# A change to a kernel

A Trainium2 kernel in Tile. Each change is traced through the code before it is run; then its result is given, and at the end why.

## The reference

~~~python
import math
import jax, jax.numpy as jnp
from jax import lax
import numpy as np
D_MODEL = 1024
BATCH = 1
SEQ = 512
DEPTH = 1
D_MIX = D_MODEL
D_RNN = D_MIX // 2
RNN_BLOCKS = 8
RNN_BW = D_RNN // RNN_BLOCKS
CONV_W = 4
RG_C = 8.0
D_ATT = D_MIX - D_RNN
HEAD_DIM = 64
N_HEADS = D_ATT // HEAD_DIM
Q_BLOCK = 128
D_FF = 2816
N_IN = 2 * D_RNN + 3 * D_ATT
EPS = 1e-6
kernel_name = "hybrid_rglru_stickbreaking_macaron"
def _rms_norm(x, g):
    xf = x.astype(jnp.float32)
    r = lax.rsqrt(jnp.mean(xf * xf, axis=-1, keepdims=True) + EPS)
    return (xf * r * g.astype(jnp.float32)).astype(x.dtype)
def _swiglu(x, w_gate, w_up, w_down):
    return (jax.nn.silu(x @ w_gate) * (x @ w_up)) @ w_down
def _lin_combine(left, right):
    a1, b1 = left
    a2, b2 = right
    return a1 * a2, a2 * b1 + b2
def _rg_lru_group(xr, gate, conv_w, conv_b, w_a, b_a, w_x, b_x, lam):
    bsz, seq, _ = xr.shape
    kern = conv_w.astype(xr.dtype)[:, None, :]
    xc = lax.conv_general_dilated(
        xr, kern, window_strides=(1,), padding=[(CONV_W - 1, 0)],
        dimension_numbers=("NWC", "WIO", "NWC"), feature_group_count=D_RNN,
    ) + conv_b
    xb = xc.reshape(bsz, seq, RNN_BLOCKS, RNN_BW)
    r = jax.nn.sigmoid(jnp.einsum("bsnc,ncd->bsnd", xb, w_a).reshape(bsz, seq, D_RNN) + b_a)
    i = jax.nn.sigmoid(jnp.einsum("bsnc,ncd->bsnd", xb, w_x).reshape(bsz, seq, D_RNN) + b_x)
    log_a = RG_C * r.astype(jnp.float32) * jax.nn.log_sigmoid(lam.astype(jnp.float32))
    a = jnp.exp(log_a)
    mult = jnp.sqrt(-jnp.expm1(2.0 * log_a))
    b = mult * (i * xc).astype(jnp.float32)
    _, h = lax.associative_scan(_lin_combine, (a, b), axis=1)
    return h.astype(xr.dtype) * jax.nn.gelu(gate)
def _stick_breaking(q, k, v):
    seq = q.shape[2]
    k_pos = jnp.arange(seq)
    kf = k.astype(jnp.float32)
    vf = v.astype(jnp.float32)
    def block(i):
        start = i * Q_BLOCK
        qb = lax.dynamic_slice_in_dim(q, start, Q_BLOCK, axis=2).astype(jnp.float32)
        z = jnp.einsum("bhqd,bhkd->bhqk", qb, kf)
        q_pos = start + jnp.arange(Q_BLOCK)
        causal = k_pos[None, :] < q_pos[:, None]
        log_beta = jax.nn.log_sigmoid(z)
        log_1m = jnp.where(causal, jax.nn.log_sigmoid(-z), 0.0)
        tail = lax.cumsum(log_1m, axis=log_1m.ndim - 1, reverse=True) - log_1m
        w = jnp.where(causal, jnp.exp(log_beta + tail), 0.0)
        return jnp.einsum("bhqk,bhkd->bhqd", w, vf)
    out = lax.map(block, jnp.arange(seq // Q_BLOCK))
    nb, bsz, nh, qb, dh = out.shape
    out = jnp.transpose(out, (1, 0, 3, 2, 4)).reshape(bsz, seq, nh * dh)
    return out.astype(q.dtype)
def setup_inputs(seed: int = 0) -> dict:
    key = jax.random.key(seed)
    ks = jax.random.split(key, 24)
    f32 = jnp.float32
    def nrm(k, shape, scale):
        return jax.random.normal(k, shape, f32) * scale
    def gain(k, n):
        return 1.0 + 0.02 * jax.random.normal(k, (DEPTH, n), f32)
    a_base = jax.random.uniform(ks[13], (DEPTH, D_RNN), f32, 0.9, 0.999)
    s = a_base ** (1.0 / RG_C)
    rg_lambda = jnp.log(s) - jnp.log1p(-s)
    return {
        "x": nrm(ks[0], (BATCH, SEQ, D_MODEL), 1.0),
        "ffn1_norm": gain(ks[1], D_MODEL),
        "ffn1_w_gate": nrm(ks[2], (DEPTH, D_MODEL, D_FF), D_MODEL ** -0.5),
        "ffn1_w_up": nrm(ks[3], (DEPTH, D_MODEL, D_FF), D_MODEL ** -0.5),
        "ffn1_w_down": nrm(ks[4], (DEPTH, D_FF, D_MODEL), D_FF ** -0.5),
        "mix_norm": gain(ks[5], D_MODEL),
        "w_in": nrm(ks[6], (DEPTH, D_MODEL, N_IN), D_MODEL ** -0.5),
        "conv_w": nrm(ks[7], (DEPTH, CONV_W, D_RNN), CONV_W ** -0.5),
        "conv_b": nrm(ks[8], (DEPTH, D_RNN), 0.01),
        "rg_w_a": nrm(ks[9], (DEPTH, RNN_BLOCKS, RNN_BW, RNN_BW), RNN_BW ** -0.5),
        "rg_b_a": nrm(ks[10], (DEPTH, D_RNN), 0.01),
        "rg_w_x": nrm(ks[11], (DEPTH, RNN_BLOCKS, RNN_BW, RNN_BW), RNN_BW ** -0.5),
        "rg_b_x": nrm(ks[12], (DEPTH, D_RNN), 0.01),
        "rg_lambda": rg_lambda,
        "q_norm": gain(ks[14], HEAD_DIM),
        "k_norm": gain(ks[15], HEAD_DIM),
        "rnn_out_norm": gain(ks[16], D_RNN),
        "attn_out_norm": gain(ks[17], D_ATT),
        "w_out": nrm(ks[18], (DEPTH, D_MIX, D_MODEL), D_MIX ** -0.5),
        "ffn2_norm": gain(ks[19], D_MODEL),
        "ffn2_w_gate": nrm(ks[20], (DEPTH, D_MODEL, D_FF), D_MODEL ** -0.5),
        "ffn2_w_up": nrm(ks[21], (DEPTH, D_MODEL, D_FF), D_MODEL ** -0.5),
        "ffn2_w_down": nrm(ks[22], (DEPTH, D_FF, D_MODEL), D_FF ** -0.5),
    }
def reference(x, ffn1_norm, ffn1_w_gate, ffn1_w_up, ffn1_w_down, mix_norm, w_in,
              conv_w, conv_b, rg_w_a, rg_b_a, rg_w_x, rg_b_x, rg_lambda,
              q_norm, k_norm, rnn_out_norm, attn_out_norm, w_out,
              ffn2_norm, ffn2_w_gate, ffn2_w_up, ffn2_w_down):
    bsz, seq, _ = x.shape
    scale = 1.0 / math.sqrt(HEAD_DIM)
    for l in range(DEPTH):
        x = x + 0.5 * _swiglu(_rms_norm(x, ffn1_norm[l]), ffn1_w_gate[l], ffn1_w_up[l], ffn1_w_down[l])
        h = _rms_norm(x, mix_norm[l])
        proj = h @ w_in[l]
        xr, gate, q, k, v = jnp.split(
            proj, [D_RNN, 2 * D_RNN, 2 * D_RNN + D_ATT, 2 * D_RNN + 2 * D_ATT], axis=-1)
        y_rnn = _rg_lru_group(xr, gate, conv_w[l], conv_b[l], rg_w_a[l], rg_b_a[l],
                              rg_w_x[l], rg_b_x[l], rg_lambda[l])
        def heads(t):
            return jnp.transpose(t.reshape(bsz, seq, N_HEADS, HEAD_DIM), (0, 2, 1, 3))
        qh = _rms_norm(heads(q), q_norm[l]) * scale
        kh = _rms_norm(heads(k), k_norm[l])
        y_att = _stick_breaking(qh, kh, heads(v))
        y = jnp.concatenate([_rms_norm(y_rnn, rnn_out_norm[l]),
                             _rms_norm(y_att, attn_out_norm[l])], axis=-1)
        x = x + y @ w_out[l]
        x = x + 0.5 * _swiglu(_rms_norm(x, ffn2_norm[l]), ffn2_w_gate[l], ffn2_w_up[l], ffn2_w_down[l])
    return x
_drawn_inputs = setup_inputs
def setup_inputs(seed=0):
    import zlib
    import numpy as np
    out = dict(_drawn_inputs(seed))
    spreads = {}
    factors = {'ffn1_norm': 5.355,
     'mix_norm': 2.892,
     'rg_b_a': 64.0,
     'rg_b_x': 64.0,
     'q_norm': 8.0,
     'k_norm': 8.0,
     'rnn_out_norm': 133.124,
     'attn_out_norm': 137.052,
     'ffn2_norm': 30.559,
     'conv_b': 6.765}
    for name, (base, spread) in spreads.items():
        noise = np.random.default_rng([zlib.crc32(name.encode()), seed]).standard_normal(out[name].shape)
        drawn = base * np.exp(spread * noise) if base else spread * noise
        out[name] = __import__('jax').numpy.asarray(drawn.astype(out[name].dtype))
    for name, factor in factors.items():
        out[name] = (out[name] * factor).astype(out[name].dtype)
    return out
~~~

## The kernel

This version passes the check below. Parts that the changes do not touch are left out, as marked.

~~~python
from contextlib import ExitStack, nullcontext
import concourse.bass as bass
import concourse.tile as tile
from concourse import mybir
from concourse.masks import make_identity
from concourse._compat import with_exitstack
F32 = mybir.dt.float32
F32R = mybir.dt.float32r
BF16 = mybir.dt.bfloat16
AF = mybir.ActivationFunctionType
ALU = mybir.AluOpType
PSUM = bass.MemoryType.PSUM
P = 128
T = 512
D = 1024
KD = D // P
DFF = 2816
NF = DFF // P
DR = 512
NJ = DR // P
NB = T // P
HD = 64
NH = 8
EPS = 1e-6
RG_C = 8.0
PLAIN = 6
CHUNKS = [6, 6, 6, 4]
TH = T // 2
WARM = 9
STEPS = "ZFZFZWZFWZWFZWZPWZFWZWZPWZFWZWPWFCWFPCCSCR"
C_G1, C_GM, C_G2 = 0, 8, 16
C_CW, C_CB, C_BA, C_BX, C_LAM = 24, 40, 44, 48, 52
C_RN, C_AN, C_QN, C_KN = 56, 60, 64, 65
NVEC = 66
@with_exitstack
def hybrid_layer_kernel(
    ctx: ExitStack,
    tc: tile.TileContext,
    xT: bass.AP,
    vecs: bass.AP,
    wg1: bass.AP,
    wu1: bass.AP,
    wd1: bass.AP,
    w_rg: bass.AP,
    w_qkv: bass.AP,
    w_gate: bass.AP,
    w_out: bass.AP,
    wg2: bass.AP,
    wu2: bass.AP,
    wd2: bass.AP,
    out: bass.AP,
):
    nc = tc.nc
    const = ctx.enter_context(tc.tile_pool(name="const", bufs=1))
    wpool = ctx.enter_context(tc.tile_pool(name="wpool", bufs=3))
    xpool = ctx.enter_context(tc.tile_pool(name="xpool", bufs=1))
    stat = ctx.enter_context(tc.tile_pool(name="stat", bufs=2))
    banks = {}
    def psum(name, **tags):
        if banks:
            banks.pop("stack").close()
        banks["stack"] = ExitStack()
        banks["pool"] = banks["stack"].enter_context(
            tc.tile_pool(name=f"ps_{name}", bufs=1, space=PSUM, reuse_waits="tile")
        )
        banks["tags"] = tags
    def f32(ap):
        return ap.bitcast(F32)
    def bank(name, tag="b"):
        return banks["pool"].tile([P, T], F32, tag=tag, name=name, bufs=banks["tags"][tag])
    mhalf = const.tile([P, 8], F32, tag="mhalf", name="mhalf")
    nc.vector.memset(mhalf, -0.5)
    vec = const.tile([P, NVEC], F32, tag="vec", name="vec")
    nc.scalar.dma_start(vec, vecs)
    warm = const.tile([P, 8], F32, tag="warm", name="warm")
    nc.scalar.activation(warm, mhalf, AF.Sigmoid)
    ones = const.tile([P, P], F32, tag="ones", name="ones")
    nc.vector.memset(ones, 1.0)
    ident = const.tile([P, P], F32, tag="ident", name="ident")
    make_identity(nc, ident)
    fut = const.tile([P, P], F32, tag="fut", name="fut")
    nc.vector.memset(fut, 0.0)
    nc.gpsimd.affine_select(
        out=fut, in_=fut, pattern=[[-1, P]], compare_op=ALU.is_gt, fill=-1e30, base=0, channel_multiplier=1
    )
    halves_b = []
    for src, n in ((ident, "ident_b"), (fut, "fut_b")):
        t = const.tile([P, 2, P], BF16, tag=n, name=n)
        for half in range(2):
            for to in range(2):
                nc.vector.tensor_copy(t[to * HD : (to + 1) * HD, half, :], src[half * HD : (half + 1) * HD, :])
        halves_b.append(t)
    ident_b, fut_b = halves_b
    x = [xpool.tile([P, T], F32, tag=f"x{k}", name=f"x{k}") for k in range(KD)]
    def weights(src, name, n=KD * P, rows=1):
        raw = wpool.tile([P, n], F32, tag="wr", name=f"r_{name}")
        nc.sync.dma_start(raw if rows == 1 else raw.rearrange("p (k m) -> p k m", k=rows), src)
        return parts(raw, name, n)
    def parts(raw, name, n):
        hi = wpool.tile([P, n], F32R, tag="wh", name=f"h_{name}", bufs=4)
        nc.scalar.copy(hi, raw)
        lo = wpool.tile([P, n], F32R, tag="wl", name=f"l_{name}", bufs=4)
        nc.vector.tensor_sub(lo, raw, f32(hi))
        return hi, lo
    def weights_early(*args):
        with tc.high_priority(offset=200):
            return weights(*args)
    def mm3(out_, wh, wl, ah, al, start, stop):
        nc.tensor.matmul(out_, wh, ah, start=start, stop=False)
        nc.tensor.matmul(out_, wh, al, start=False, stop=False)
        return nc.tensor.matmul(out_, wl, ah, start=False, stop=stop)
    class Normed:
        def __init__(self, name):
            self.name = name
            self.h, self.l = {}, {}
            self.acc = None
        def add(self, xk, gain, j):
            n = self.name
            h = xpool.tile([P, T], F32R, tag="xh", name=f"xh_{n}{j}", bufs=8)
            high = nc.scalar.activation(h, xk, AF.Copy, scale=gain)
            l = xpool.tile([P, T], F32R, tag="xl", name=f"xl_{n}{j}", bufs=8)
            nc.vector.scalar_tensor_tensor(
                l, xk, gain, f32(h), op0=ALU.mult, op1=ALU.subtract
            )
            self.h[j], self.l[j] = h, l
            return high
        def square(self, xk, j, engine=None):
            n = self.name
            if self.acc is None:
                self.acc = stat.tile([P, T], F32, tag="sqa", name=f"sqa_{n}", bufs=1)
                nc.scalar.activation(self.acc, xk, AF.Square)
            else:
                sq = stat.tile([P, T], F32, tag="sq", name=f"sq_{n}{j}")
                nc.scalar.activation(sq, xk, AF.Square)
                (engine or nc.gpsimd).tensor_add(self.acc, self.acc, sq)
        def rsqrt(self, dim, tag="y"):
            n = self.name
            pt = self.pt = bank(f"pst_{n}", tag)
            for b in range(NB):
# ... lines 140 to 146 left out
            m = stat.tile([P, NB], F32, tag="m", name=f"m_{n}")
# ... lines 148 to 150 left out
            r = stat.tile([P, NB], F32, tag="r", name=f"r_{n}")
            nc.gpsimd.tensor_tensor(r, m, mhalf[:, 0:NB], op=ALU.pow)
            self.r = r
        def spread(self, same=False):
            n, r = self.name, self.r
            pt = self.pt if same else bank(f"psr_{n}", "y")
            for b in range(NB):
                self.spreading = nc.tensor.transpose(
                    pt[:, b * P : (b + 1) * P], r[:, b : b + 1].to_broadcast([P, P]), ident
                )
            rb = stat.tile([P, T], F32, tag="rb", name=f"rb_{n}", bufs=1)
            nc.scalar.copy(rb, pt)
            self.rb = rb
    B11, B21, B22, T1, T2, T3, T4 = range(7)
    def ffn(name, xn, wg, wu, wd, first, done):
        def products(f, between=None, tag="b"):
            n = f"{name}{f}"
            c = f % 2 * KD * P
# ... lines 169 to 173 left out
            if f == 0:
                order = [(e, k) for k in range(KD) for e in each]
            for i, ((pt, wh, wl), k) in enumerate(order):
                s = slice(k * P, (k + 1) * P)
                mm3(pt, wh[:, s], wl[:, s], xn.h[k], xn.l[k], k == 0, k == KD - 1)
                if between and i == KD - 1:
                    between()
            return pg, pu
        if first:
            ahead = first()
            ahead.append(products(len(ahead), tag="y"))
        else:
            ahead = [products(0), products(1)]
            xn.rsqrt(D)
            ahead.append(products(len(ahead), xn.spread, "y"))
        rb = xn.rb
        with tc.tile_pool(name=f"ffn_{name}", bufs=1, reuse_waits="tile") as fp:
            def flat(ap):
                return ap.rearrange("p c t -> p (c t)")
            def pair_tiles(p):
                n = f"{name}{p}"
                g = fp.tile([P, 4, TH], F32, tag="g", name=f"gg{n}", bufs=2)
                u = fp.tile([P, 4, TH], F32, tag="u", name=f"uu{n}")
                return g, u
            def split(u, p, i):
                n = f"{name}{p}"
                h = fp.tile([P, 2, T], F32R, tag=f"hh{i}", name=f"hh{n}")
                l = fp.tile([P, 2, T], F32R, tag=f"hl{i}", name=f"hl{n}")
                for t in range(2):
                    src = flat(u[:, 2 * t : 2 * t + 2, :])
                    nc.scalar.copy(h[:, t, :], src)
                    nc.vector.tensor_sub(l[:, t, :], src, f32(h[:, t, :]))
                return [(h[:, t, :], l[:, t, :]) for t in range(2)]
            def plain(p, i):
                g, u = pair_tiles(p)
                for t in range(2):
                    f = 2 * p + t
                    if f == len(ahead):
                        ahead.append(products(f))
                    gg, uu = flat(g[:, 2 * t : 2 * t + 2, :]), flat(u[:, 2 * t : 2 * t + 2, :])
                    pg, pu = ahead[f]
                    nc.vector.tensor_mul(gg, pg, rb)
                    nc.scalar.activation(gg, gg, AF.Silu)
                    nc.vector.tensor_mul(uu, pu, rb)
                    last = nc.vector.tensor_mul(uu, uu, gg)
                    if f < PLAIN - 2:
                        plain.last = last
                return split(u, p, i)
            held = {}
            def operands():
                extra = [6]
                def tiles(n):
                    if extra[0]:
                        extra[0] -= 1
                        i = extra[0]
                        return [fp.tile([P, 2, TH], F32R, tag=f"x{c}{i}", name=f"x{c}_{n}") for c in "hl"]
                    return [
                        xpool.tile([P, 2, TH], F32R, tag=f"x{c}", name=f"x{c}_{n}", bufs=8) for c in "hl"
                    ]
                for k in range(KD // 2):
                    n = f"s{name}{k}"
                    b = fp.tile([P, 8, TH], F32, tag="b", name=f"b{n}")
                    for kk, o in ((2 * k, b[:, 0:2, :][:, ::-1, :]), (2 * k + 1, b[:, 2:4, :])):
                        h, l = (f32(p[kk]).rearrange("p (c t) -> p c t", c=2) for p in (xn.h, xn.l))
                        nc.vector.tensor_add(o, h, l)
                        nc.vector.tensor_mul(o, o, rb.rearrange("p (c t) -> p c t", c=2))
                    nc.vector.tensor_sub(
                        b[:, 4:8:2, :], b[:, 1:4:2, :], b[:, 0:1, :].to_broadcast([P, 2, TH])
                    )
                    for o, t, m in ((5, 4, 3), (7, 5, 2)):
                        nc.vector.scalar_tensor_tensor(
                            b[:, o, :], b[:, t, :], -1.0, b[:, m, :], op0=ALU.mult, op1=ALU.subtract
                        )
                    for s in (B11, B22, T2, T4):
                        if s == T4 and k % 2:
                            h, l, o = *operands.last, 1
                        else:
                            h, l = tiles(f"{n}_{s}")
                            o = 0
                        w = 1 if s == T4 else 2
                        if w == 1:
                            operands.last = h, l
                        src = b[:, s + 1 : s + 1 + w, :]
                        nc.scalar.copy(h[:, o : o + w, :], src)
                        nc.vector.tensor_sub(l[:, o : o + w, :], src, f32(h[:, o : o + w, :]))
                        for i in range(w):
                            held[k, s + i] = h[:, o + i, :], l[:, o + i, :]
            def matrix(w, c, p):
                n = f"{c}{name}{p}"
                q = 4 * P
                raw = fp.tile([P, 4, q], F32, tag="raw", name=f"r{n}", bufs=3)
                nc.sync.dma_start(raw, w[p].rearrange("p (s w) -> p s w", s=4))
                sums = fp.tile([P, 3, q], F32, tag="sums", name=f"s{n}", bufs=2)
                with tc.issue_after(plain.last.ins):
                    nc.vector.tensor_add(sums[:, 1, :], raw[:, 2, :], raw[:, 0, :])
                s1 = raw[:, 0, :]
                nc.vector.tensor_add(s1, s1, raw[:, 1, :])
                nc.vector.tensor_add(sums[:, 0, :], raw[:, 2, :], s1)
                nc.vector.tensor_add(sums[:, 2, :], raw[:, 3, :], sums[:, 0, :])
                groups = [
                    [raw[:, 2:4, :]],
                    [sums[:, 0:1, :], raw[:, 0:1, :]],
                    [sums[:, 1:3, :]],
                    [raw[:, 1:2, :]],
                ]
                ws = []
                def get(group):
                    if group < len(ws):
                        return ws[group]
                    width = sum(a.shape[1] for a in groups[group]) * q
                    hi = wpool.tile([P, width], F32R, tag="wh", name=f"h_{n}{group}", bufs=4)
                    lo = wpool.tile([P, width], F32R, tag="wl", name=f"l_{n}{group}", bufs=4)
                    o = 0
                    for a in groups[group]:
                        a = flat(a)
                        to = slice(o, o + a.shape[1])
                        nc.scalar.copy(hi[:, to], a)
                        nc.vector.tensor_sub(lo[:, to], a, f32(hi[:, to]))
                        o += a.shape[1]
                    ws.append((hi, lo))
                    return hi, lo
                px, py = (bank(f"p{i}{n}", "b")[:, :TH] for i in "xy")
                def product(pt, group, half, b, start):
                    wh, wl = get(group)
                    for k in range(KD // 2):
                        s = slice((half * 4 + k) * P, (half * 4 + k + 1) * P)
                        bh, bl = held[k, b]
                        for i, (l, r) in enumerate(((wh, bh), (wh, bl), (wl, bh))):
                            nc.tensor.matmul(
                                pt, l[:, s], r, start=start and k == 0 and i == 0,
                                stop=k == KD // 2 - 1 and i == 2, skip_group_check=True,
                            )
                return [
                    (px, 0, 0, B11, True), (py, 0, 1, B21, True),
                    (px, 1, 0, T2, False), (py, 1, 1, T1, True),
                    (px, 2, 0, T3, False), (py, 2, 1, B22, False),
                    (px, 3, 0, T4, False),
                ], product
            def fast(p, i):
                g, u = pair_tiles(p)
                def keep(o, c):
                    def after(pt):
                        nc.scalar.copy(o[:, c, :], pt)
                    return after
                def add(o, c):
                    def after(pt):
                        nc.vector.tensor_add(o[:, c, :], pt, o[:, c, :])
                    return after
                def last_gate(pt):
                    nc.scalar.activation(g[:, 2, :], pt, AF.Silu, scale=-1.0)
                both = {}
                for c, w, o, end in (("g", wg, g, last_gate), ("u", wu, u, keep(u, 2))):
                    after = [keep(o, 0), add(o, 0), keep(o, 1), keep(o, 3), add(o, 3), add(o, 1), end]
                    steps, product = matrix(w, c, p)
                    both[c] = [(product, *z) for z in zip(steps, after)]
                for c in "g0 g1 u0 u1 g2 g3 u2 u3 g4 g5 u4 g6 u5 u6".split():
                    product, step, after = both[c[0]][int(c[1])]
                    product(*step)
                    after(step[0])
                    if c == "g5":
                        nc.scalar.activation(flat(g[:, 0:2, :]), flat(g[:, 0:2, :]), AF.Silu)
                        nc.scalar.activation(g[:, 3, :], g[:, 3, :], AF.Silu, scale=-1.0)
                nc.vector.tensor_mul(u[:, 0:2, :], u[:, 0:2, :], g[:, 0:2, :])
                nc.vector.scalar_tensor_tensor(
                    u[:, 2:4, :], u[:, 2:4, :], -1.0, g[:, 2:4, :], op0=ALU.mult, op1=ALU.mult
                )
                return split(u, p, i)
            f0 = 0
            for nf in CHUNKS:
                hs = []
                for i in range(nf // 2):
                    p = f0 // 2 + i
                    hs += (plain if 2 * p < PLAIN else fast)(p, i)
                last = f0 + nf == NF
                for k in range(KD):
                    n = f"{name}{f0}_{k}"
                    per = 2 if last else 1
                    if k % per == 0:
                        src = wd[k : k + per, :, f0 * P : (f0 + nf) * P].rearrange("k p m -> p k m")
                        two = weights(src, f"d{n}", per * nf * P, per)
                    wh, wl = (w[:, k % per * nf * P : (k % per + 1) * nf * P] for w in two)
                    cuts = (0, 3 * P, T) if last and done is None and k == KD - 1 else (0, T)
                    for t0, t1 in zip(cuts, cuts[1:]):
                        t = slice(t0, t1)
                        pt = bank(f"pd{n}_{t0}", "y")
                        for i in range(nf):
                            s = slice(i * P, (i + 1) * P)
                            mm3(pt[:, t], wh[:, s], wl[:, s], hs[i][0][:, t], hs[i][1][:, t], i == 0, i == nf - 1)
                        nc.vector.scalar_tensor_tensor(
                            x[k][:, t], pt[:, t], 0.5, x[k][:, t], op0=ALU.mult, op1=ALU.add
                        )
                        if last and done is None:
                            nc.sync.dma_start(out[:, k, t], x[k][:, t])
                    if last and done is not None:
                        done(k)
                if f0 == 0:
                    operands()
                f0 += nf
    psum("ffn_a", b=4, y=4)
    pt = bank("warm")
    for _ in range(WARM):
        nc.tensor.matmul(pt[:, :P], ones, ones, start=True, stop=True)
    n1 = Normed("a")
    def first_products():
        with tc.tile_pool(name="first", bufs=1, reuse_waits="tile") as fi:
            ws = [(w, f) for f in range(3) for w in (wg1, wu1)]
            raw, hi, lo, pts = [], [], [], []
            last = None
            for i in range(len(ws)):
                raw.append(fi.tile([P, KD * P], F32, tag=f"wr{i}", name=f"first_r{i}"))
                hi.append(fi.tile([P, KD * P], F32R, tag=f"wh{i}", name=f"first_h{i}"))
                lo.append(fi.tile([P, KD * P], F32R, tag=f"wl{i}", name=f"first_l{i}"))
                pts.append(bank(f"first_p{i}", "by"[i // 4]))
            for kk in range(KD // 2):
                s = slice(2 * kk * P, (2 * kk + 2) * P)
                nc.sync.dma_start(x[2 * kk], xT[:, 2 * kk, :])
                for i, (w, f) in enumerate(ws):
                    nc.sync.dma_start(raw[i][:, s], w[f // 2][:, f % 2 * KD * P :][:, s])
                nc.sync.dma_start(x[2 * kk + 1], xT[:, 2 * kk + 1, :])
            for kk in range(KD // 2):
                s = slice(2 * kk * P, (2 * kk + 2) * P)
                ks = (2 * kk, 2 * kk + 1)
                for k in ks:
                    n1.add(x[k], vec[:, C_G1 + k : C_G1 + k + 1], k)
                    if k == ks[0]:
                        for i in range(len(ws)):
                            if i == 0 or kk == 0 and i % 2 == 0:
                                nc.vector.tensor_copy(hi[i][:, s], raw[i][:, s])
                            else:
                                copied = nc.scalar.copy(hi[i][:, s], raw[i][:, s])
                                last = copied if kk == 1 else last
                        for i in range(len(ws)):
                            nc.vector.tensor_sub(lo[i][:, s], raw[i][:, s], f32(hi[i][:, s]))
                if kk == KD // 2 - 2:
                    with tc.issue_after(last.ins):
                        for k in range(KD):
                            n1.square(x[k], k, nc.vector)
                for k in ks:
                    s = slice(k * P, (k + 1) * P)
                    if k == KD - 1:
                        n1.rsqrt(D)
                    for wp, xp in ((hi, n1.h), (hi, n1.l), (lo, n1.h)):
                        if k == KD - 1 and wp is lo:
                            n1.spread()
                        for i in range(len(ws)):
                            nc.tensor.matmul(
                                pts[i],
                                wp[i][:, s],
                                xp[k],
                                start=k == 0 and wp is hi and xp is n1.h,
                                stop=k == KD - 1 and wp is lo,
                            )
        return [(pts[i], pts[i + 1]) for i in range(0, len(ws), 2)]
    nm = Normed("m")
    def into(norm, c, squares=True):
        def done(k):
            done.last = norm.add(x[k], vec[:, c + k : c + k + 1], k)
            if squares:
                norm.square(x[k], k)
        return done
    ffn("a", n1, wg1, wu1, wd1, first_products, into(nm, C_GM))
    psum("mix", b=6, y=2)
    mix = ctx.enter_context(ExitStack())
    mp = mix.enter_context(tc.tile_pool(name="mix", bufs=2, reuse_waits="tile"))
    lam = vec[:, C_LAM : C_LAM + NJ]
    sm = [mp.tile([P, NJ], F32, tag=f"lam{i}", name=f"lam{i}", bufs=1) for i in range(5)]
    nc.scalar.activation(sm[0], lam, AF.Abs)
    nc.scalar.activation(sm[0], sm[0], AF.Sigmoid, scale=-1.0)
    nc.vector.tensor_scalar(sm[1], sm[0], -1.0, 2.0, op0=ALU.mult, op1=ALU.add)
    nc.vector.reciprocal(sm[1], sm[1])
    nc.vector.tensor_mul(sm[1], sm[1], sm[0])
    nc.vector.tensor_mul(sm[2], sm[1], sm[1])
    nc.vector.tensor_scalar(sm[3], sm[2], 1.0 / 17, 1.0 / 15, op0=ALU.mult, op1=ALU.add)
    for d in (13, 11, 9, 7, 5, 3, 1):
        nc.vector.tensor_mul(sm[3], sm[3], sm[2])
        nc.vector.tensor_scalar_add(sm[3], sm[3], 1.0 / d)
    nc.vector.tensor_mul(sm[3], sm[3], sm[1])
    nc.vector.tensor_scalar(sm[4], lam, -1.0, 0.0, op0=ALU.mult, op1=ALU.max)
    nc.vector.scalar_tensor_tensor(sm[4], sm[3], 2.0, sm[4], op0=ALU.mult, op1=ALU.add)
    half_c = mp.tile([P, NJ], F32, tag="half_c", name="half_c", bufs=1)
    nc.vector.tensor_scalar_mul(half_c, sm[4], RG_C / 2)
    neg_c = mp.tile([P, NJ], F32, tag="neg_c", name="neg_c", bufs=1)
    nc.vector.tensor_scalar_mul(neg_c, sm[4], -RG_C)
    gq = mp.tile([P, 1], F32, tag="gq", name="gq", bufs=1)
    nc.vector.tensor_scalar_mul(gq, vec[:, C_QN : C_QN + 1], HD**-0.5)
    gk = vec[:, C_KN : C_KN + 1]
    def weights_gate():
        raw = wpool.tile([P, NJ * P], F32, tag="wr", name="gate_r")
        nc.sync.dma_start(raw, w_gate)
        hi = rp.tile([P, NJ * P], F32R, tag="gate_h", name="gate_h", bufs=1)
        nc.scalar.copy(hi, raw)
        lo = rp.tile([P, NJ * P], F32R, tag="gate_l", name="gate_l", bufs=1)
        nc.vector.tensor_sub(lo, raw, f32(hi))
        return hi, lo
    def v1(c):
        return vec[:, c : c + 1]
    rnn = ExitStack()
    rp = rnn.enter_context(tc.tile_pool(name="rnn", bufs=1, reuse_waits="tile"))
    tau = rp.tile([P, NJ, T], F32, tag="tau", name="tau")
    dec = rp.tile([P, NJ, T], F32, tag="dec", name="dec")
    ix, gel, conv, box = [], [], [], {}
    def project(j, between=None):
        ws = [weights_early(w_rg[c], f"{n}{j}") for c, n in ((j, "xr"), (NJ + j, "ga"))]
        pts = [bank(f"p{n}{j}", "y" if (j, n) == (0, "ga") else "b") for n in ("xr", "ga")]
        order = [(i, k) for i in range(2) for k in range(KD)]
        if j == 0:
            order = [(i, k) for k in range(KD) for i in range(2)]
        for i, k in order:
            s = slice(k * P, (k + 1) * P)
            (wh, wl), ks = ws[i], [kk for ii, kk in order if ii == i]
            mm3(pts[i], wh[:, s], wl[:, s], nm.h[k], nm.l[k], k == ks[0], k == ks[-1])
            if between and (i, k) == order[KD - 1]:
                between()
        return pts
    def convolve(j, pr, pg):
        xr = rp.tile([P, T + 3], F32, tag="xr", name=f"xr{j}")
        nc.vector.memset(xr[:, 0:3], 0.0)
        nc.vector.tensor_mul(xr[:, 3:], pr, nm.rb)
        g = rp.tile([P, T], F32, tag=f"gel{j}", name=f"gel{j}")
        nc.vector.tensor_mul(g, pg, nm.rb)
        xc = rp.tile([P, T], F32, tag="xc", name=f"xc{j}", bufs=2)
# ... lines 495 to 501 left out
        xch = rp.tile([P, T], F32R, tag="xch", name=f"xch{j}", bufs=2)
        nc.scalar.copy(xch, xc)
        xcl = rp.tile([P, T], F32R, tag="xcl", name=f"xcl{j}", bufs=2)
        nc.vector.tensor_sub(xcl, xc, f32(xch))
        conv.append((xc, xch, xcl))
        g2 = rp.tile([P, T], F32, tag="g2", name=f"g2{j}")
        nc.scalar.activation(g2, g, AF.Square)
        k0 = 2.0 * (2.0 / 3.141592653589793) ** 0.5
        engine = nc.vector if j == NJ - 1 else nc.gpsimd
        engine.tensor_scalar(g2, g2, k0 * 0.044715, k0, op0=ALU.mult, op1=ALU.add)
        engine.tensor_mul(g2, g2, g)
        box["gelu"] = nc.scalar.activation(g2, g2, AF.Sigmoid)
        nc.gpsimd.tensor_mul(g, g, g2)
        gel.append(g)
    def gate(j, after=None):
# ... lines 517 to 519 left out
        halves = [slice(half * HD, (half + 1) * HD) for half in range(2)]
        with tc.issue_after(after.ins) if after else nullcontext():
            for n, (w, y) in enumerate(((gate_h, xch), (gate_h, xcl), (gate_l, xch))):
                for pt, rows in zip(pts, halves):
                    box["gated"] = nc.tensor.matmul(pt, w[rows, s], y[rows, :], start=n == 0, stop=n == 2)
        i = rp.tile([P, T], F32, tag=f"ix{j}", name=f"ix{j}")
# ... lines 526 to 555 left out
    def rnn_out():
        yn.spread(same=True)
        for j in range(NJ):
            nc.vector.tensor_mul(gel[j], gel[j], yn.rb)
            h = xpool.tile([P, T], F32R, tag="xh", name=f"yrh{j}", bufs=8)
            nc.scalar.activation(h, gel[j], AF.Copy, scale=v1(C_RN + j))
            l = xpool.tile([P, T], F32R, tag="xl", name=f"yrl{j}", bufs=8)
            nc.vector.scalar_tensor_tensor(
                l, gel[j], v1(C_RN + j), f32(h), op0=ALU.mult, op1=ALU.subtract
            )
            yrh.append(h)
            yrl.append(l)
    def weights_out(k, c, n):
        src = w_out[k : k + n, :, c * DR : (c + 1) * DR].rearrange("k p m -> p k m")
        wh, wl = weights_early(src, f"o{c}_{k}", n * DR, n)
        return [[p[:, i * DR : (i + 1) * DR] for p in (wh, wl)] for i in range(n)]
    qkT = {}
    for n in "qk":
        for p in "hl":
            qkT[n + p] = mp.tile([P, NJ, T], F32R, tag=f"{n}T{p}", name=f"{n}T{p}", bufs=1)
    v = []
    def project_qkv(c, n, between):
        pts = [bank(f"p{n}{b}", "y" if n == "v" and b > 1 else "b") for b in range(NB)]
        done, after = 0, None
        for kk in range(KD // 2):
            wh, wl = (weights if n == "v" and kk == 0 else weights_early)(w_qkv[c, kk], f"{n}{kk}")
            ks = (2 * kk, 2 * kk + 1)
            order = [(k, b) for k in ks for b in range(NB)]
            if kk == KD // 2 - 1 or n == "v" and kk == 0:
                order = [(k, b) for b in range(NB) for k in ks]
            for k, b in order:
                t = slice(b * P, (b + 1) * P)
                s = slice((k % 2) * DR, (k % 2 + 1) * DR)
                with tc.issue_after(after.ins) if after else nullcontext():
                    last = mm3(pts[b], nm.h[k][:, t], nm.l[k][:, t], wh[:, s], wl[:, s], k == 0, k == KD - 1)
                done += 1
                if done in between:
                    after = between[done](last) or after
        return pts
    def heads(ap):
        return ap.rearrange("p (h d) -> p h d", h=NH)
    def norm_heads(n, pts):
        nats = []
        for b in range(NB):
            rb = nm.r[:, b : b + 1]
            sq = rp.tile([P, DR], F32, tag="nsq", name=f"nsq{n}{b}", bufs=1)
            nc.scalar.activation(sq, pts[b], AF.Square, scale=rb)
            m = stat.tile([P, NH], F32, tag="m8", name=f"m8{n}{b}")
            nc.vector.tensor_reduce(m, heads(sq), axis=mybir.AxisListType.X, op=ALU.add)
            nc.vector.tensor_scalar(m, m, 1.0 / HD, EPS, op0=ALU.mult, op1=ALU.add)
            r = stat.tile([P, NH], F32, tag="r8", name=f"r8{n}{b}")
            nc.gpsimd.tensor_tensor(r, m, mhalf, op=ALU.pow)
            tag, bufs = ("nat", 3) if n == "q" else (("xch", "xcl")[b % 2], 2)
            nat = rp.tile([P, DR], F32, tag=tag, name=f"nat{n}{b}", bufs=bufs)
            nc.vector.scalar_tensor_tensor(
# ... lines 611 to 618 left out
        return nats
    def turn(n, nats, blocks=range(NB), after=None):
        for b in blocks:
            nat = nats[b]
            pt = bank(f"pt{n}{b}")
            with tc.issue_after(after.ins) if after else nullcontext():
                for j in range(NJ):
                    s = slice(j * P, (j + 1) * P)
                    last = nc.tensor.transpose(pt[:, s], nat[:, s], ident)
            gain = gq if n == "q" else gk
            dh = qkT[n + "h"][:, :, b * P : (b + 1) * P]
            dl = qkT[n + "l"][:, :, b * P : (b + 1) * P]
# ... lines 631 to 641 left out
    convolve(1, *pj[1])
    pq = project_qkv(0, "q", {16: lambda last: gate(0), 28: lambda last: gate(1)})
    nq = norm_heads("q", pq)
    pj.append(project(2))
    convolve(2, *pj[2])
    turn("q", nq)
    pj.append(project(3, lambda: gate(2)))
    convolve(3, *pj[3])
    def gate_and_recur(last):
        gate(3, last)
        recur()
        return box["gated"]
# ... lines 654 to 656 left out
    pv = project_qkv(
        2,
        "v",
        {
            10: lambda last: yn.rsqrt(DR, "b"),
            14: lambda last: rnn_out(),
            19: lambda last: turn("k", nk, (0, 1), last),
            21: lambda last: turn("k", nk, (2,), last),
            24: lambda last: turn("k", nk, (3,), last),
        },
    )
    for b in range(NB):
        rb = nm.r[:, b : b + 1]
        v.append(mp.tile([P, DR], F32, tag=f"v{b}", name=f"v{b}", bufs=1))
# ... lines 671 to 673 left out
    def weigh_out(pt, ws, yh, yl, js):
        wh, wl = ws
        for j in js:
            s = slice(j * P, (j + 1) * P)
            last = mm3(pt, wh[:, s], wl[:, s], yh[j], yl[j], j == 0, j == NJ - 1)
        return last
    W = 3 * P
    with tc.tile_pool(name="att", bufs=2, reuse_waits="tile") as ap:
# ... lines 682 to 684 left out
        for qbs in ((3,), (2,), (1, 0)):
            w = sum(qb + 1 for qb in qbs) * P
            m = ap.tile([P, 2 * w], F32, tag=f"m{qbs[0]}", name=f"marks{qbs[0]}", bufs=1)
# ... lines 688 to 695 left out
        last = []
        def step():
            return tc.issue_after(last[-1].ins) if last else nullcontext()
        def weigh(qbs, pair):
            pzs = [bank(f"pz{qbs[0]}_{h}", "z") for h in pair]
            col = 0
            for qb in qbs:
                n = (qb + 1) * P
                nn = max(n, 256)
                for a, b in (("qh", "kh"), ("qh", "kl"), ("ql", "kh")):
                    with step():
                        for i, h in enumerate(pair):
                            rows = slice(i * HD, (i + 1) * HD)
                            both = nc.tensor.matmul(
# ... lines 710 to 716 left out
                for half in range(2):
                    with step():
                        for i in range(2):
                            rows = slice(i * HD, (i + 1) * HD)
# ... lines 721 to 730 left out
            s = ap.tile([P, 2, col], F32, tag="s", name=f"s{u}")
            be = ap.tile([P, 2, col], F32, tag="be", name=f"be{u}", bufs=3)
            rest = ap.tile([P, 2, col], F32, tag="rest", name=f"rest{u}", bufs=1)
            for i in range(2):
                left = nc.scalar.activation(s[:, i, :], pzs[i][:, :col], AF.Sigmoid, scale=-1.0)
            with tc.issue_after(left.ins):
                for i in range(2):
                    nc.scalar.activation(be[:, i, :], pzs[i][:, :col], AF.Sigmoid)
            flat = [t.rearrange("p h c -> p (h c)") for t in (s, be, rest)]
            n = 2 * col - 1
            nc.vector.tensor_tensor_scan(
# ... lines 742 to 750 left out
        def turn_weights(qbs, be, ws):
            nb = sum(qb + 1 for qb in qbs)
            pws = [bank(f"pw{qbs[0]}_{i}", "w") for i in range(2)]
            for i, (pw, wt) in enumerate(zip(pws, ws)):
                with step():
                    for b in range(nb):
                        turned = nc.tensor.transpose(
# ... lines 758 to 769 left out
        def attend(pair, py, ws):
            for b in range(NB):
                with step():
                    for i, h in enumerate(pair):
                        both = nc.tensor.matmul(
                            py[i * HD : (i + 1) * HD, b * P :],
                            v[b][:, h * HD : (h + 1) * HD],
                            ws[i][:, b * W + b * P : b * W + T],
                            start=b == 0,
                            stop=b == NB - 1,
                        )
                last.append(both)
        def take(j, py):
            gain = v1(C_AN + j)
            h = xpool.tile([P, T], F32R, tag="xh", name=f"yah{j}", bufs=8)
            nc.scalar.activation(h, py, AF.Copy, scale=gain)
            l = xpool.tile([P, T], F32R, tag="xl", name=f"yal{j}", bufs=8)
            na.square(py, j, nc.vector)
            nc.vector.scalar_tensor_tensor(l, py, gain, f32(h), op0=ALU.mult, op1=ALU.subtract)
            yah.append(h)
            yal.append(l)
# ... lines 791 to 794 left out
        def next_weights(c):
            if not pending[c]:
                pending[c].extend(weights_out((len(out_r), len(begun))[c], c, 2))
            return pending[c].pop(0)
        def begin(tag):
            w = next_weights(1)
            pt = bank(f"po1_{len(begun)}", tag)
            with step():
                last.append(weigh_out(pt, w, yah, yal, range(NJ - 1)))
            begun.append((pt, w))
        for what in STEPS:
            if what == "Z":
                scored.append(weigh(*units[len(scored)]))
            elif what == "W":
                qbs, pair = units[turned]
                if pair not in ws:
                    ws[pair] = [ap.tile([P, 4 * W + P], F32, tag="wt", name=f"wt{h}", bufs=4) for h in pair]
                turn_weights(qbs, scored[turned], ws[pair])
                turned += 1
            elif what == "F":
                w = next_weights(0)
                pt = bank(f"po0_{len(out_r)}", "w" if len(out_r) == 1 else "o")
                with step():
                    both = weigh_out(pt, w, yrh, yrl, range(NJ))
                last.append(both)
                k = len(out_r)
                out_r.append(ap.tile([P, T], F32, tag="yo", name=f"yr{k}", bufs=2))
# ... lines 822 to 825 left out
            elif what == "S":
                with step():
                    na.rsqrt(DR)
                last.append(na.summed)
            elif what == "R":
                with step():
                    na.spread()
                last.append(na.spreading)
            else:
                py = bank(f"py{done_p}", "y")
                attend(pairs[done_p], py, ws[pairs[done_p]])
# ... lines 837 to 840 left out
        for k in range(KD):
            if k == len(begun):
                begin("zw"[k % 2])
            pt, w = begun[k]
            with step():
                last.append(weigh_out(pt, w, yah, yal, [NJ - 1]))
            tmp = ap.tile([P, T], F32, tag="yo", name=f"yo{k}", bufs=2)
# ... lines 848 to 854 left out
    psum("ffn_b", y=4, b=4)
    ffn("b", n2, wg2, wu2, wd2, None, None)
    banks["stack"].close()
_INS = [
    "xT", "vecs", "wg1", "wu1", "wd1", "w_rg", "w_qkv", "w_gate", "w_out", "wg2", "wu2", "wd2",
]
def _layout(x, ffn1_norm, ffn1_w_gate, ffn1_w_up, ffn1_w_down, mix_norm, w_in,
# ... lines 862 to 865 left out
    def cols(v):
        return np.asarray(v).reshape(-1, P).T
    def by_block(w):
        k, n = w.shape
        return w.reshape(k // P, P, n // P, P).transpose(2, 1, 0, 3).reshape(n // P, P, k)
    def by_pairs(w):
        o = by_block(w).reshape(NF, P, KD, P)
        o = np.concatenate([o[:, :, 0::2], o[:, :, 1::2]], axis=2).reshape(NF, P, KD * P)
        o = np.concatenate([o[1::2], o[0::2]], axis=2)
        b = by_block(w)
        o[: PLAIN // 2] = np.concatenate([b[0:PLAIN:2], b[1:PLAIN:2]], axis=2)
        return o
    w = np.asarray(w_in)[0]
    qkv = w[:, 2 * DR :].reshape(KD // 2, 2, P, 3, DR).transpose(3, 0, 2, 1, 4)
    def gates(a, x):
        a, x = np.asarray(a)[0], np.asarray(x)[0]
        o = np.empty((P, NJ, P), a.dtype)
        for n in range(2 * NJ):
            r = (n % 2) * HD
            o[r : r + HD, n // 2, r : r + HD] = a[n]
            o[r : r + HD, n // 2, HD - r : 2 * HD - r] = x[n]
        return o.reshape(P, NJ * P)
    def swapped(v):
        return np.asarray(v).reshape(-1, 2, HD)[:, ::-1].reshape(-1)
    vecs = np.concatenate(
        [
# ... lines 892 to 894 left out
            cols(np.tile(np.asarray(q_norm[0]), 2)), cols(np.tile(np.asarray(k_norm[0]), 2)),
# ... lines 896 to 913 left out
def kernel(**inputs):
# ... lines 915 to 920 left out
    for name in _INS:
        a = laid[name]
        arrays[f"in_{name}"] = a
        args.append(nc.dram_tensor(f"in_{name}", a.shape, mybir.dt.from_np(a.dtype), kind="ExternalInput").ap())
    args.append(nc.dram_tensor("out_yT", (P, KD, T), F32, kind="ExternalOutput").ap())
# ... lines 926 to 931 left out
~~~

## The check

Each version is built for the chip and then run in the instruction-level simulator with its race detector on. The run must end, and the outputs must be finite and agree with the reference within bounds. A version can fail by a data race, a semaphore race, a deadlock, NaN or inf, wrong values, a read of memory that it has not written, or a refusal by the build. The simulator fills memory that was never written with NaN and refuses most reads of bytes that still belong to an earlier tile. Tile gives a tile its slot at its first write; tiles of one tag take their slots in the order in which the code first writes them, while other ready work may be reordered; a deadlock over slots is found when the kernel is built. The race detector takes semaphore waits and drains, with what follows from them, as order. Queue order serves between TensorE's matmuls and transposes, except in the row-tile case below; on another engine it does not order a compute instruction's write after an earlier compute instruction's read, whatever the distance. It also counts as data races, when nothing orders them, two engines on one PSUM bank and 32-partition quadrant, reads included; two matmuls from different row tiles of one tiling mode into one bank and quadrant; and two Pool instructions in which different Q7 cores both read or both write the same 16 partitions, the cores being counted from each operand's start partition. A wait on an engine's compute instruction covers its earlier compute instructions. Most reads of SBUF or PSUM bytes last written under another tensor's name are refused, padding included.

## Change 1, to the kernel above

~~~diff
--- before.py
+++ after.py
@@ -26,6 +26,7 @@
 PLAIN = 6
 CHUNKS = [6, 6, 6, 4]
 TH = T // 2
+BETWEEN = (0, 2, 4, 6, 8, 10, 11, 12)
 WARM = 9
 STEPS = "ZFZFZWZFWZWFZWZPWZFWZWZPWZFWZWPWFCWFPCCSCR"
 C_G1, C_GM, C_G2 = 0, 8, 16
@@ -309,7 +310,7 @@
                     (px, 2, 0, T3, False), (py, 2, 1, B22, False),
                     (px, 3, 0, T4, False),
                 ], product
-            def fast(p, i):
+            def fast(p, i, between):
                 g, u = pair_tiles(p)
                 def keep(o, c):
                     def after(pt):
@@ -326,7 +327,10 @@
                     after = [keep(o, 0), add(o, 0), keep(o, 1), keep(o, 3), add(o, 3), add(o, 1), end]
                     steps, product = matrix(w, c, p)
                     both[c] = [(product, *z) for z in zip(steps, after)]
-                for c in "g0 g1 u0 u1 g2 g3 u2 u3 g4 g5 u4 g6 u5 u6".split():
+                between = iter(between)
+                for z, c in enumerate("g0 g1 u0 u1 g2 g3 u2 u3 g4 g5 u4 g6 u5 u6".split()):
+                    for _ in range(8 if z == 0 else 0):
+                        next(between, lambda: None)()
                     product, step, after = both[c[0]][int(c[1])]
                     product(*step)
                     after(step[0])
@@ -338,14 +342,11 @@
                     u[:, 2:4, :], u[:, 2:4, :], -1.0, g[:, 2:4, :], op0=ALU.mult, op1=ALU.mult
                 )
                 return split(u, p, i)
-            f0 = 0
-            for nf in CHUNKS:
-                hs = []
-                for i in range(nf // 2):
-                    p = f0 // 2 + i
-                    hs += (plain if 2 * p < PLAIN else fast)(p, i)
+            def down(f0, nf, hs):
                 last = f0 + nf == NF
-                for k in range(KD):
+                two = None
+                def block(k):
+                    nonlocal two
                     n = f"{name}{f0}_{k}"
                     per = 2 if last else 1
                     if k % per == 0:
@@ -366,9 +367,21 @@
                             nc.sync.dma_start(out[:, k, t], x[k][:, t])
                     if last and done is not None:
                         done(k)
-                if f0 == 0:
+                return [lambda k=k: block(k) for k in range(KD)]
+            f0, rest = 0, []
+            for nf in CHUNKS:
+                hs = []
+                for i in range(nf // 2):
+                    p = f0 // 2 + i
+                    hs += plain(p, i) if 2 * p < PLAIN else fast(p, i, rest)
+                rest = down(f0, nf, hs)
+                f0 += nf
+                if f0 <= PLAIN or f0 == NF:
+                    for step in rest:
+                        step()
+                    rest = []
+                if f0 == PLAIN:
                     operands()
-                f0 += nf
     psum("ffn_a", b=4, y=4)
     pt = bank("warm")
     for _ in range(WARM):
~~~

### Trace

1. The hunks, in order.
 - Hunk 1 adds the constant `BETWEEN`.
 - Hunk 2 gives `fast` a parameter `between`.
 - Hunk 3 makes an iterator of it and calls up to 8 items at `z == 0`, before the first `product`.
 - Hunk 4 removes the chunk loop and makes the down projection a factory `down`, with a `block(k)` and a nonlocal `two`. It touches wpool tags wr/wh/wl, PSUM tag y, `x[k]`, and the operands in tags hh0..2 and hl0..2.
 - Hunk 5 returns 8 lambdas and rebuilds the chunk loop with `rest`, a flush rule, and `operands()` under `f0 == PLAIN`.

2. `BETWEEN`: no printed changed line reads it. The code uses `8 if z == 0 else 0`. It has no effect.

3. Closure capture. `lambda k=k: block(k)` fixes k. `f0`, `nf`, `hs` and `last` belong to one call of `down`, so the outer `f0 += nf` does not reach them. `two` is assigned at `k % per == 0`: with `per` 1 that is every k, and with `per` 2 the odd k uses the value left by the even k. A full pass in order 0..7 is sound.

4. Chunk 0, by hand. f0=0, nf=6: p=0,1,2 give 0,2,4 < 6, so `plain` runs. `rest = down(0, 6, hs)`, f0 becomes 6, `f0 <= PLAIN` holds, 8 steps run, `rest = []`, then `operands()`. That is the old order: the down projection of the first chunk, then the operands. `held` is written before any `fast`, so this part closes.

5. Chunk 1: f0=6, p=3,4,5 all call `fast(p, i, [])`. `next(between, lambda: None)()` returns the default eight times, harmlessly. `rest = down(6, 6, hs)`, f0=12. Neither 12 <= 6 nor 12 == 22 holds, so the 8 steps remain pending.

6. Chunk 2: f0=12, p=6,7,8, each called as `fast(p, i, rest)`. Does the second call see an exhausted list? `rest` is a list. `between = iter(between)` rebinds only the local name and makes a fresh iterator on each call; nothing pops from `rest`. It is reassigned only after the `for i` loop. Therefore p=6 runs blocks 0..7 of chunk 1, p=7 runs them all again, and p=8 a third time.

7. The effect of one run is `scalar_tensor_tensor(x[k][:, t], pt[:, t], 0.5, x[k][:, t], op0=ALU.mult, op1=ALU.add)`. It is a read-modify-write of `x[k]`, so each run adds half the chunk product again. `pt` is a fresh bank y with `i == 0` as start, so each run computes the same full product. Chunk 1 is thus added three times.

8. Chunk 3: `rest = down(12, 6, hs)`, f0=18, pending. p=9 and p=10 both run it, so chunk 2 is added twice. Then `down(18, 4, hs)` reaches f0=22 and is flushed once. `done(k)` is called only there, so the next norm takes a finite but wrong x.

9. Do the repeats read a tile whose slot has gone to another? hh0 has one buffer. In code order `split(u, 6, 0)` writes the new hh0 before the p=7 and p=8 repeats read the old one. Tile's release of the old tile depends on all its accessors, so the new write waits for the third repeat, and the old bytes stay intact. A stale read closes on that; it becomes a question of a slot deadlock.

10. Deadlock: can the third repeat run while split(6) waits? Tag u has one buffer too, and u6 is read by split(6), so u7's first write (`keep(u, 0)` of p=7) also waits. The repeat at p=8 needs wh tiles first written after the eight of p=7, in the order G0,U0,G1,U1,G2,U2,G3,U3, over 4 slots.
 - U0 needs only the matmuls u0 and u1 into px and py, so it is released without u7.
 - U1 is held: u2 and u3 write px and py again after evacuations that need u7.
 - The g side writes g7. Tag g has two buffers and g5 is finished, so G0..G3 all proceed.
 - G2 takes G0's slot, U2 takes U0's, G3 takes G1's, U3 takes G2's. U1, U2, U3 are stuck, and G3 still completes.
 - The first down tile therefore takes G3's slot, and the other seven follow through that same slot. wl has the same count.

11. The remaining needs of the third repeat. wr has three buffers and is used here only by `weights`. Bank tag y is separate from the b banks held by p=7's u products. The b banks of p=8 are not first written before the blocks. The reads of hh0..hh2 from chunk 1 are long ready, and x follows earlier additions. So the third repeat can finish, release old hh0, and let split(6), u7 and the rest continue. This needs the ready work to pass the blocked work, which Tile allows. No cycle is forced.

12. Chunk 3 in the same way: u9 waits for split(8), which writes hh2 after chunk 1's tile is released, already true. Thus p=9's products finish, split(9) waits for the second repeat at p=10, and that repeat's wh tiles need only p=9's to be released. No cycle is found there either.

13. Races and legality. No new kind of operand appears: the matmul, copy, subtract and DMA lines are those of the old block. Tile's dependency tracking orders the repeated x additions against each other, and the y banks are released by tile. No new tag or size enters, so no space question arises.

14. Weighing. The repeated additions follow from printed lines on every schedule that completes: weights 3 and 2 on two of the four chunks, in both feed-forward layers, far outside rounding. The values stay finite. A slot deadlock at the build would come first, but the count in step 10 leaves exactly one wh slot to pass through, so it is the lesser possibility, depending on the scheduler. The forecast is wrong values.

Verdict before the run: it gives wrong values (chance of passing: 3 in 100).

### Result

The version gave wrong values.

~~~text
output 0 (1, 512, 1024): relative error 1.623e+00 (under 2e-2 is asked for); farthest at (0, 385, 407): 2944.894287109375 for 45.6263313293457
~~~

## Trying a fix

Steps 6 to 8 found this fault: the list from `down` is walked afresh by every `fast`, and the relative error 1.623 fits those repeated additions to `x[k]`. The repair must let each block run once; a one-shot iterator returned by `down` does that and keeps the deferral.

~~~diff
--- before.py
+++ after.py
@@ -368,5 +368,5 @@
                     if last and done is not None:
                         done(k)
-                return [lambda k=k: block(k) for k in range(KD)]
+                return iter([lambda k=k: block(k) for k in range(KD)])
             f0, rest = 0, []
             for nf in CHUNKS:
~~~

`iter(between)` on an iterator gives the same iterator, so p=6 and p=9 each consume eight blocks and later pairs get the default. The flush loop still runs the first and last chunks. Blocks precede the `split` that overwrites hh0 and hl0, so no old operand is needed later. No size or tag changes. The remaining risk is a slot cycle over wh, wl or raw in the new order, but each down tile waits only for earlier products. Chance of passing: 93 in 100.

The patched version passed the check.

The run confirms that consuming each block once restores the values and that this order builds without a slot deadlock; it was not run on a chip. The patch cures the fault and adds no synchronisation. The deferral stays, but `BETWEEN` is still unread: p=6 and p=9 run all eight blocks ahead of their first product, so no block falls between the later products. No other printed place hands out such a list.

## Why change 1 failed

The rule is plain Python: `iter` over a list returns a new iterator each time and takes nothing from the list, while `iter` over an iterator returns that same iterator. Before the change each block ran inline in `for k in range(KD)`, once per chunk, so its in-place addition could not be repeated. The failing program itself contains the surplus additions, so a chip would give wrong sums too; not run.

The trace in hindsight. The cause was reached rightly: step 6 decided it, and steps 7 and 8 gave the counts, 3 and 2, which the code confirms. The eight blocks per run, the slot order G0,U0,G1,U1,G2,U2,G3,U3 and the four wh slots all recount. The first result settles the doubt of steps 10 to 12: the build found no slot deadlock, and the run ended with finite values. Steps 11 and 12 leaned on the scheduler letting ready work pass blocked work, which the check's own text allows. No step rested on left-out lines. In the patched version the iterator is exhausted before the second `fast` call of a chunk, so a repeat behind `split` does not arise.

To carry over. When inline work becomes a list of deferred closures handed to a callee inside a loop, count how often each closure runs: a fresh `iter` over an uncleared list replays it, and an accumulating body adds its product again.
